# A change to a kernel

A Trainium2 kernel in Tile for eight cores. Each change is traced through the code before it is run; then its result is given, and at the end why.

## The inputs

From the reference program:

~~~python
D_MODEL = 1024
BATCH = 1
SEQ = 256
DEPTH = 2
EPS = 1e-6
HEAD_DIM = 64
ATT_HEADS = 4
ATT_WIDTH = ATT_HEADS * HEAD_DIM
DILATED_PATTERNS = ((128, 1), (512, 4), (2048, 16))
ATT_BLOCK = 128
REL_BUCKETS = 32
REL_MAX_DISTANCE = 2048
GLA_HEADS = 4
GLA_DK = 64
GLA_DV = 128
GLA_RANK = 16
GLA_TAU = 16.0
GLA_CHUNK = 64
CONV_CH = 256
CONV_WIDTH = 3
MIX_WIDTH = ATT_WIDTH + GLA_HEADS * GLA_DV + CONV_CH
SPLIT_SIZES = (ATT_WIDTH, ATT_WIDTH, ATT_WIDTH,
               GLA_HEADS * GLA_DK, GLA_HEADS * GLA_DK,
               GLA_HEADS * GLA_DV, GLA_HEADS * GLA_DV,
               GLA_RANK,
               CONV_CH, CONV_CH, CONV_CH)
IN_COLS = 3 * ATT_WIDTH + 2 * GLA_HEADS * GLA_DK + 2 * GLA_HEADS * GLA_DV + GLA_RANK + 3 * CONV_CH
FFN_DENSE = 2816
N_EXPERTS = 8
TOP_K = 2
FFN_EXPERT = 3584
N_DENSE = (DEPTH + 1) // 2
N_MOE = DEPTH // 2
kernel_name = "hybrid_dilated_gla_shortconv_moe"
_drawn_inputs = setup_float32
def setup_float32(seed: int = 0) -> dict:
    key = jax.random.key(0)
    ks = jax.random.split(key, 20)
    f32 = jnp.float32
    def nrm(k, shape, fan_in):
        return jax.random.normal(k, shape, f32) * fan_in ** -0.5
    def gain(k, shape):
        return 1.0 + 0.02 * jax.random.normal(k, shape, f32)
    return {
        "x": jax.random.normal(ks[0], (BATCH, SEQ, D_MODEL), f32),
        "w_mix_in": nrm(ks[1], (DEPTH, D_MODEL, IN_COLS), D_MODEL),
        "w_mix_out": nrm(ks[2], (DEPTH, MIX_WIDTH, D_MODEL), MIX_WIDTH),
        "g_mix": gain(ks[3], (DEPTH, D_MODEL)),
        "rel_bias": 0.2 * jax.random.normal(ks[4], (REL_BUCKETS, ATT_HEADS), f32),
        "gla_w_gate": nrm(ks[5], (DEPTH, GLA_RANK, GLA_HEADS * GLA_DK), GLA_RANK),
        "gla_b_gate": 0.1 * jax.random.normal(ks[6], (DEPTH, GLA_HEADS * GLA_DK), f32),
        "gla_g_norm": gain(ks[7], (DEPTH, GLA_DV)),
        "conv_w": nrm(ks[8], (DEPTH, CONV_WIDTH, CONV_CH), CONV_WIDTH),
        "g_ffn": gain(ks[9], (DEPTH, D_MODEL)),
        "ffn_w1": nrm(ks[10], (N_DENSE, D_MODEL, FFN_DENSE), D_MODEL),
        "ffn_w3": nrm(ks[11], (N_DENSE, D_MODEL, FFN_DENSE), D_MODEL),
        "ffn_w2": nrm(ks[12], (N_DENSE, FFN_DENSE, D_MODEL), FFN_DENSE),
        "moe_router": nrm(ks[13], (N_MOE, D_MODEL, N_EXPERTS), D_MODEL),
        "moe_w1": nrm(ks[14], (N_MOE, N_EXPERTS, D_MODEL, FFN_EXPERT), D_MODEL),
        "moe_w3": nrm(ks[15], (N_MOE, N_EXPERTS, D_MODEL, FFN_EXPERT), D_MODEL),
        "moe_w2": nrm(ks[16], (N_MOE, N_EXPERTS, FFN_EXPERT, D_MODEL), FFN_EXPERT),
        "g_final": gain(ks[17], (D_MODEL,)),
    }
def setup_float32(seed=0):
    import zlib
    import numpy as np
    out = dict(_drawn_inputs(seed))
    spreads = {}
    factors = {}
    for name, (base, spread) in spreads.items():
        noise = np.random.default_rng([zlib.crc32(name.encode()), seed]).standard_normal(out[name].shape)
        drawn = base * np.exp(spread * noise) if base else spread * noise
        out[name] = __import__('jax').numpy.asarray(drawn.astype(out[name].dtype))
    for name, factor in factors.items():
        out[name] = (out[name] * factor).astype(out[name].dtype)
    return out
def setup_inputs():
    return {k: jnp.asarray(v).astype(jnp.bfloat16) for k, v in setup_float32(0).items()}
~~~

## The kernel

This version passes the check below.

~~~python
import contextlib
import math
import numpy as np
import concourse.bass as bass
from concourse import mybir
F32 = mybir.dt.float32
F16 = mybir.dt.float16
BF = mybir.dt.bfloat16
ACT = mybir.ActivationFunctionType
ALU = mybir.AluOpType
AX = mybir.AxisListType
ENG = mybir.EngineType
GROUP = [list(range(8))]
EPS = 1e-6
CAP = 96
REST = 160
RING = 28
WARM = 6
N_START = 3
N_FFN = 6
N_MIX = 15
MESH = ("core_a", "core_b", "hbm")
PAIR = ("core_a", "core_b")
def input_shard_spec():
    return {
        "w_mix_out": (None, None, MESH),
        "rel_bias": (None, PAIR),
        "gla_w_gate": (None, None, PAIR),
        "gla_b_gate": (None, PAIR),
        "conv_w": (None, None, PAIR),
        "g_ffn": (None, MESH),
        "g_final": (MESH,),
        "ffn_w1": (None, None, MESH),
        "ffn_w3": (None, None, MESH),
        "ffn_w2": (None, MESH, None),
        "moe_router": (None, MESH, None),
        "moe_w1": (None, MESH, None, None),
        "moe_w3": (None, MESH, None, None),
        "moe_w2": (None, MESH, None, None),
    }
def _bucket(d):
    max_exact = 16
    if d < max_exact:
        return d
    r = np.float32(np.log(np.float32(d) / np.float32(max_exact))) / np.float32(math.log(2048 / max_exact))
    return min(max_exact + int(np.float32(r) * np.float32(16)), 31)
def _tables():
    onehot = np.zeros((32, 384), np.float16)
    lnm = np.full((1, 384), -1e30, np.float32)
    for u in range(384):
        d = 255 - u
        if d < 0:
            continue
        m = (1 if d <= 128 else 0) + (1 if d % 4 == 0 else 0) + (1 if d % 16 == 0 else 0)
        if m:
            onehot[_bucket(d), u] = 1
            lnm[0, u] = math.log(m)
    s, t = np.arange(128)[:, None], np.arange(256)[None, :]
    half = np.concatenate([np.eye(128), s < t[:, :128], s <= t % 128], axis=1).astype(np.float16)
    flip = np.eye(128, dtype=np.float32)[::-1].copy()
    return onehot, lnm, half, flip
def kernel(tc, ins, outs):
    nc = tc.nc
    V, A, P, T, S = nc.vector, nc.scalar, nc.gpsimd, nc.tensor, nc.sync
    onehot_np, lnm_np, half_np, flip_np = _tables()
    with contextlib.ExitStack() as st:
        sb = st.enter_context(tc.sbuf_pool(name="sb", bufs=1))
        mw = st.enter_context(tc.sbuf_pool(name="mw", bufs=RING))
        ps = st.enter_context(tc.psum_pool(name="ps", bufs=8))
        st.enter_context(tc.manual_schedule(engines={ENG.PE, ENG.SP, ENG.Activation, ENG.DVE}))
        def tile(name, shape, dt=F32, bufs=1):
            return sb.tile(shape, dt, name=name, tag=name, bufs=bufs)
        def big(dt=F16):
            return sb.tile([128, 2048], dt, name="big", tag="big", bufs=4)
        def big8():
            return big().rearrange("p (r t) -> p r t", r=8)
        def tmp(n=256, p=128):
            return sb.tile([128, 258], F32, name="tmp", tag="tmp", bufs=12)[0:p, 0:n]
        def ring(k):
            return mw.tile([128, 2048], BF, name="w", tag="w").rearrange("p (k f) -> p k f", k=k)
        def spare():
            return mw.tile([128, 2048], F16, name="w16", tag="w")
        def bank(dt=F32):
            return ps.tile([128, 512 if dt == F32 else 1024], dt, name="bank", tag="bank", bufs=8)
        def act(out, in_, func, bias=0.0, scale=1.0):
            return A.activation(out=out, in_=in_, func=func, bias=bias, scale=scale)
        def ts(out, in0, s1, op0, s2=None, op1=None, eng=V):
            if op1 is None:
                return eng.tensor_scalar(out=out, in0=in0, scalar1=s1, scalar2=None, op0=op0)
            return eng.tensor_scalar(out=out, in0=in0, scalar1=s1, scalar2=s2, op0=op0, op1=op1)
        def tt(out, in0, in1, op, eng=V):
            return eng.tensor_tensor(out=out, in0=in0, in1=in1, op=op)
        def stt(out, in0, scalar, in1, op0, op1, eng=V):
            return eng.scalar_tensor_tensor(out=out, in0=in0, scalar=scalar, in1=in1, op0=op0, op1=op1)
        def const(name, arr, dt, q=A):
            t = tile(name, list(arr.shape), dt)
            q.dma_start(out=t[:], in_=nc.inline_tensor(arr, name="tab_" + name)[:, :])
            return t
        def xbuf(name, shape, dt=F16):
            t = tile(name, shape, dt)
            shared.append(t[:])
            return t[:]
        shared = []
        mg = xbuf("xa", [128, 8, 256])
        hTb = hr = xbuf("xb", [128, 8, 256])
        recv = xbuf("xc", [128, 8, 256])
        yr2 = recv[0:80]
        sall = xbuf("sall", [8, 256], BF)
        la = xbuf("la", [128, 8, 18], F32)
        yr = xbuf("yr", [CAP, 8, 128])
        sa = xbuf("sa", [128, 8, 2], F32)
        cc = st.enter_context(tc.collective(replica_groups=GROUP, shared_outs=shared, sems=14))
        sems = list(cc.sems)
        A.preload_act_table_set("natural_log_exp_and_others")
        x_rows = big(BF).rearrange("p (t d) -> p t d", t=2)
        xin = ins["x"][0].rearrange("(t p) d -> p t d", p=128)
        for t in range(2):
            S.dma_start(out=x_rows[:, t, :], in_=xin[:, t, :])
        gm_b = tile("gm_b", [128, 8], BF)
        rb_b = tile("rb_b", [32, 1], BF)
        vec_b = tile("vec_b", [128, 40], BF)
        vec = tile("vec", [128, 40], F32)
        wg = tile("wg", [128, 2, 64], BF)
        bg_b = tile("bg_b", [128, 2], BF)
        with nc.allow_non_contiguous_dma(reason="small vectors"):
            A.dma_start(out=gm_b[:], in_=ins["g_mix"][0].rearrange("(k p) -> p k", p=128))
            half = const("half", half_np, F16)
            P.dma_start(out=wg[64:80], in_=ins["gla_w_gate"].rearrange("l r c -> r l c"))
            for p0 in (0, 64):
                P.dma_start(out=bg_b[p0 : p0 + 64, :], in_=ins["gla_b_gate"].rearrange("l p -> p l"))
            onehot = const("onehot", onehot_np, F16, P)
            P.dma_start(out=rb_b[:], in_=ins["rel_bias"][:, :])
            lnm = const("lnm", lnm_np, F32, P)
        vec2_b = tile("vec2_b", [128, 40], BF)
        vec2 = tile("vec2", [128, 40], F32)
        def small(col, n, src, p0=0, p1=128):
            vec_b_ = vec_b if 10 <= col < 20 else vec2_b
            with nc.allow_non_contiguous_dma(reason="small vectors"):
                S.dma_start(out=vec_b_[p0:p1, col : col + n], in_=src)
        ident, strict, causal = half[:, 0:128], half[:, 128:256], half[:, 256:512]
        pid = S.partition_id()
        j = S.snap(pid // 2)
        par = S.snap(pid % 2)
        offs = {}
        vpid = V.partition_id()
        vpar = V.snap(vpid % 2, min_val=0, max_val=1)
        def load_mix_in(l, gate=None):
            w = tile("wmix", [128, 8, 400], BF)
            wi = ins["w_mix_in"][l].rearrange("(k p) f -> p k f", p=128)
            for dst, even, odd, n in (
                (320, 1344 + 128 * j, 2576 + 64 * j, 64),
                (384, 2304, 2304, 16),
                (0, 768 + 64 * j, 64 * j, 64),
                (64, 1024 + 64 * j, 256 + 64 * j, 64),
                (128, 1792 + 128 * j, 2320 + 64 * j, 64),
                (192, 1856 + 128 * j, 2832 + 64 * j, 64),
                (256, 1280 + 128 * j, 512 + 64 * j, 64),
            ):
                if n == 16:
                    col = even
                else:
                    if dst not in offs:
                        offs[dst] = nc.s_assert_within(S.snap(even * (1 - par) + odd * par), 0, 3024, skip_runtime_bounds_check_because="a column offset of w_mix_in for some core")
                    col = offs[dst]
                load(w[:, :, dst : dst + n], wi[:, :, bass.ds(col, n)], gate)
            return w
        def load_mix_out(l, gate=None):
            w = tile("wout", [128, 8, 128], BF)
            src = ins["w_mix_out"][l]
            load(w[:, 0:8:2], src[256:768, :].rearrange("(r p) d -> p r d", p=128), gate)
            load(w[64:128, 1:8:2], src[0:256, :].rearrange("(r p) d -> p r d", p=64), gate)
            load(w[0:64, 1:8:2], src[768:1024, :].rearrange("(r p) d -> p r d", p=64), gate)
            return w
        def load(dst, src, gate=None):
            d = S.dma_start(out=dst, in_=src)
            if gate is not None:
                tc.add_manual_dep(
                    d.ins, gate.ins.name,
                    mybir.DependencyInfo(mybir.DependencyClass.Sync, mybir.DependencyReason.DATA),
                    reason="paced load",
                )
        def moe_loads():
            while True:
                for g in range(-1, 15):
                    for m, u in ((1, g + 1), (3, g), (2, g - 1)):
                        if 0 <= u < 14:
                            f = slice(256 * u, 256 * u + 256)
                            if m == 2:
                                t = ring(2)
                                yield (m, u), t, ins["moe_w2"][0, 0][f, :].rearrange("(k p) f -> p k f", p=128)
                            else:
                                t = ring(8)
                                src = ins["moe_w1" if m == 1 else "moe_w3"][0, 0][:, f]
                                yield (m, u), t, src.rearrange("(k p) f -> p k f", p=128)
        moe_iter = moe_loads()
        units = {}
        halves = []
        def prefetch(n, gate=None):
            for _ in range(n):
                if not halves:
                    if len(units) == 42:
                        return
                    key, t, src = next(moe_iter)
                    units[key] = t
                    h = t.shape[1] // 2
                    halves.extend([(t[:, 0:h], src[:, 0:h]), (t[:, h:], src[:, h:])])
                load(*halves.pop(0), gate)
        V.memset(vec_b[:], 0.0)
        V.memset(vec2_b[:], 0.0)
        ones16 = tile("ones16", [128, 512], F16)
        V.memset(ones16[:], 1.0)
        eps = tile("eps", [128, 1])
        V.memset(eps[:], EPS)
        onesb = tile("onesb", [128, 128], BF)
        V.memset(onesb[:], 1.0)
        onesf = tile("onesf", [128, 128], F32)
        V.memset(onesf[:], 1.0)
        def warm(n):
            b = bank()
            for _ in range(n):
                T.matmul(b[:], lhsT=ones16[:, 0:128], rhs=ones16[:], start=True, stop=True)
        warm(5)
        identb = tile("identb", [128, 128], BF)
        V.tensor_copy(identb[:], ident)
        gm = tile("gm", [128, 8])
        V.tensor_copy(gm[:], gm_b[:])
        bgf = tile("bgf", [128, 2])
        hn = tile("hn", [128, 2])
        halfneg = tile("halfneg", [128, 1])
        bscr = nc.dram_tensor("bias_rows", [1, 384], F32)
        bh = tmp()
        rb16 = tile("rb16", [32, 1], F16)
        brow_s = tile("brow_s", [1, 384])
        flip = tile("flip", [128, 128])
        def bias_row():
            V.tensor_copy(rb16[:], rb_b[:])
            brow = bank()
            T.matmul(brow[0:1, 0:384], lhsT=rb16[:], rhs=onehot[:], start=True, stop=True)
            tt(brow_s[:], brow[0:1, 0:384], lnm[:], ALU.add)
        wm = [load_mix_in(0), None]
        G, C = slice(0, 64), slice(64, 128)
        cg = tile("cg", [128, 256], F16)
        junk = tile("junk", [128, 1024], BF)
        ssx = tile("ssx", [128, 2])
        A.activation(out=junk[:], in_=x_rows[:, 0, :], func=ACT.Square, accum_out=ssx[:, 0:1])
        A.activation(out=junk[:], in_=x_rows[:, 1, :], func=ACT.Square, accum_out=ssx[:, 1:2])
        hT0 = big8()
        for k in range(8):
            tp = bank(BF)
            for t in range(2):
                T.transpose(tp[:, 128 * t : 128 * t + 128], x_rows[:, t, 128 * k : 128 * k + 128], identb[:])
            if k in (0, 1, 3, 5, 7):
                ts(hT0[:, k, :], tp[:, 0:256], gm[:, k : k + 1], ALU.mult)
            else:
                act(hT0[:, k, :], tp[:, 0:256], ACT.Copy, scale=gm[:, k : k + 1])
        rx = tile("rx", [128, 2])
        act(rx[:], ssx[:], ACT.Ln, bias=eps[:], scale=1.0 / 1024)
        act(rx[:], rx[:], ACT.Exp, scale=-0.5)
        V.tensor_copy(bgf[:], bg_b[:])
        V.memset(hn[:, 0:1], -0.5)
        V.memset(hn[:, 1:2], 0.0)
        V.tensor_copy(halfneg[:], hn[:, bass.ds(vpar, 1)])
        V.memset(cg[C], 1.0)
        dgs = [tmp(128), tmp(128)]
        for t in range(2):
            ts(dgs[t], ident, rx[:, t : t + 1], ALU.mult)
        bias_row()
        xT = tile("xT", [128, 256])
        rbc0 = tmp()
        wdiag = tile("wdiag", [64, 2, 3, 64], F16)
        bias = tile("bias", [128, 256])
        identf = tile("identf", [128, 128])
        def rstd0():
            rb = bank()
            for t in range(2):
                T.matmul(rb[:, 128 * t : 128 * t + 128], lhsT=onesf[:], rhs=dgs[t], start=True, stop=True)
            V.tensor_copy(rbc0, rb[:, 0:256])
            return rbc0
        def extra0():
            V.tensor_copy(vec[:], vec_b[:])
            for l in range(2):
                for i in range(3):
                    c = 14 + 3 * l + i
                    ts(wdiag[:, l, i, :], half[0:64, 0:64], vec[0:64, c : c + 1], ALU.mult, eng=P)
            bflip = bank()
            T.matmul(bflip[:, 0:256], lhsT=flip[:], rhs=bh, start=True, stop=True)
            act(bias[:], bflip[:, 0:256], ACT.Copy)
        def residual0():
            xob = tile("xob", [128, 2, 128], BF)
            V.tensor_copy(xob[:], x_rows[:, :, bass.ds(128 * vpid, 128)])
            tpx = bank(BF)
            for t in range(2):
                T.transpose(tpx[:, 128 * t : 128 * t + 128], xob[:, t, :], identb[:])
            V.tensor_copy(xT[:], tpx[:, 0:256])
            V.tensor_copy(identf[:], ident)
        small(12, 2, ins["gla_g_norm"].rearrange("l p -> p l"))
        small(14, 6, ins["conv_w"].rearrange("l w p -> p (l w)"), 0, 64)
        S.dma_start(out=flip[:], in_=nc.inline_tensor(flip_np, name="tab_flip")[:, :])
        S.dma_start(out=bscr[:, :], in_=brow_s[:])
        wo = [load_mix_out(0), None]
        small(8, 2, ins["g_ffn"].rearrange("l p -> p l"))
        small(20, 1, ins["g_mix"][1, bass.ds(128 * pid, 128)].rearrange("(p o) -> p o", o=1))
        small(21, 1, ins["g_final"].rearrange("(p o) -> p o", o=1))
        small(24, 8, ins["moe_router"][0])
        S.dma_start(out=bh, in_=bass.AP(bscr, 0, [[1, 128], [1, 256]]))
        fw = {}
        for name in ("ffn_w1", "ffn_w3"):
            for h in range(2):
                t = mw.tile([128, 2048], BF, name="w", tag="w")[:, 0:1408].rearrange("p (k f) -> p k f", k=4)
                load(t, ins[name][0, 512 * h : 512 * h + 512, :].rearrange("(k p) f -> p k f", p=128))
                fw[name, h] = t
        fw2 = [ring(2), ring(2)]
        load(fw2[0], ins["ffn_w2"][0, 0:256, :].rearrange("(k p) f -> p k f", p=128))
        load(fw2[1][0:96, 0, :], ins["ffn_w2"][0, 256:352, :])
        prefetch(N_START)
        def gather(pairs):
            got = []
            for d, src_, pat in pairs:
                sem = sems.pop(0)
                got.append((sem, cc.remote_dma_broadcast_einops(d, src_, remote_sem=sem, repeat=pat), d))
            for sem, inc, d in got:
                cc.wait_inc(sem, inc, acquire=[d])
        def alltoall(dst, src_):
            sem = sems.pop(0)
            inc = cc.remote_dma_broadcast_einops(dst, src_, remote_sem=sem, rearrange="R p S f -> S p R f")
            cc.wait_inc(sem, inc, acquire=[dst])
        E36 = math.exp(36.0)
        def mix(l, hT, rstd, rcol, extra=None):
            w = wm[l]
            def proj(c0, m):
                b = bank()
                for k in range(8):
                    T.matmul(b[0:m, 0:256], lhsT=w[:, k, c0 : c0 + m], rhs=hT[:, k, :], start=(k == 0), stop=(k == 7))
                return b
            def blocks(c0):
                b = bank()
                for t in range(2):
                    for k in range(8):
                        T.matmul(
                            b[64 * t : 64 * t + 64, 0:128],
                            lhsT=w[:, k, c0 : c0 + 64],
                            rhs=hT[:, k, 128 * t : 128 * t + 128],
                            start=(k == 0),
                            stop=(k == 7),
                        )
                return b
            up = tile("up", [64, 258], F16)
            P.memset(up[:, 0:2], 0.0)
            pv = bank()
            for k in range(8):
                T.matmul(pv[0:80, 0:256], lhsT=w[:, k, 320:400], rhs=hT[:, k, :], start=(k == 0), stop=(k == 7))
                if k == 5:
                    rbc = rstd()
            pvs = tile("pvs", [80, 256], F16)
            stt(pvs[:], pv[0:80, 0:256], 1.0, rbc[0:80], ALU.mult, ALU.mult)
            rb2 = tmp(128)
            V.tensor_copy(rb2[G], rbc[G, 0:128])
            V.tensor_copy(rb2[C], rbc[C, 128:256])
            pq = blocks(0)
            qa = tile("qa", [128, 128], F16)
            stt(qa[:], pq[:, 0:128], 0.125, rb2, ALU.mult, ALU.mult)
            zb = bank()
            for t, p in ((0, G), (1, C)):
                T.matmul(zb[p, 0:128], lhsT=wg[64:80, l, :], rhs=pvs[64:80, 128 * t : 128 * t + 128], start=True, stop=True)
            az, mz, cum, dd = (tmp(128) for _ in range(4))
            bg = bgf[:, l : l + 1]
            act(az, zb[:, 0:128], ACT.Abs, bias=bg)
            act(az, az, ACT.Exp, scale=-1.0)
            act(az, az, ACT.Ln, bias=1.0)
            pk = blocks(64)
            ts(mz, zb[:, 0:128], bg, ALU.add, 0.0, ALU.min)
            ka = tile("ka", [128, 128], F16)
            stt(ka[:], pk[:, 0:128], 1.0, rb2, ALU.mult, ALU.mult)
            kd = tile("kd", [128, 128], F16)
            V.tensor_copy(kd[C], ka[G])
            pc = proj(128, 128)
            sb_ = bank()
            T.matmul(sb_[:, 0:128], lhsT=qa[C], rhs=kd[C], start=True, stop=True)
            T.matmul(sb_[:, 128:256], lhsT=qa[C], rhs=ka[C], start=True, stop=True)
            sb0 = bank()
            T.matmul(sb0[:, 0:128], lhsT=qa[G], rhs=ka[G], start=True, stop=True)
            vb = [bank(), bank()]
            def values(t):
                for k in range(8):
                    T.matmul(
                        vb[t][:, 0:128],
                        lhsT=hT[:, k, 128 * t : 128 * t + 128],
                        rhs=w[:, k, 256:384],
                        start=(k == 0),
                        stop=(k == 7),
                    )
            values(0)
            V.tensor_tensor_scan(out=cum, data0=mz, data1=az, initial=0.0, op0=ALU.add, op1=ALU.subtract)
            ts(dd, cum, cum[:, 63:64], ALU.subtract, -576.0, ALU.max)
            rd = tile("rd", [128, 1])
            ts(rd[G], cum[G, 127:128], 1.0 / 16, ALU.mult)
            c_sb = tile("c_sb", [128, 256], F32)
            stt(c_sb[:], pc[:, 0:256], 1.0, rbc, ALU.mult, ALU.mult)
            ek, eq, ex, kt, qt = (tmp(128) for _ in range(5))
            act(ek, dd, ACT.Exp, scale=-1.0 / 16)
            act(eq, dd, ACT.Exp, scale=1.0 / 16)
            act(ex[G], cum[G], ACT.Exp, scale=-1.0 / 16, bias=rd[G])
            act(ex[C], cum[C], ACT.Exp, scale=1.0 / 16)
            stt(kt, ek, 1.0 / E36, ka[:], ALU.max, ALU.mult)
            stt(qt, eq, E36, qa[:], ALU.min, ALU.mult)
            kl = tile("kl", [128, 128], F16)
            ql = tile("ql", [128, 128], F16)
            tt(kl[C], ka[G], ex[G], ALU.mult, eng=P)
            tt(ql[C], qa[C], ex[C], ALU.mult, eng=P)
            ab, ab0 = bank(), bank()
            T.matmul(ab0[:, 0:128], lhsT=kt[G], rhs=qt[G], start=True, stop=True)
            T.matmul(ab[:, 0:128], lhsT=kt[C], rhs=qt[C], start=True, stop=True)
            values(1)
            abx = bank()
            T.matmul(abx[:, 0:128], lhsT=kl[C], rhs=ql[C], start=True, stop=True)
            e2 = tmp()
            act(e2, c_sb[:], ACT.Exp, scale=-1.0)
            v_sb = tile("v_sb", [128, 2, 128], F16)
            act(v_sb[:, 0, :], vb[0][:, 0:128], ACT.Copy, scale=rcol()[:, 0:1])
            lg = tile("lg", [128, 384])
            mx = tile("mx", [128, 2])
            sm = tile("sm", [128, 2])
            pr = tile("pr", [128, 384], F16)
            at = tile("at", [128, 384], F16)
            parts = ((0, 0, 256, sb_), (1, 256, 128, sb0))
            def logits():
                for t, c, n, src in parts:
                    V.tensor_tensor_reduce(
                        out=lg[:, c : c + n], in0=src[:, 0:n], in1=bias[:, 256 - n : 256], scale=1.0, scalar=-3e38,
                        op0=ALU.add, op1=ALU.max, accum_out=mx[:, t : t + 1],
                    )
                ts(mx[:], mx[:], -1.0, ALU.mult)
            def probs(i):
                for t, c, n, _ in parts[i : i + 1]:
                    A.activation(
                        out=pr[:, c : c + n], in_=lg[:, c : c + n], func=ACT.Exp, bias=mx[:, t : t + 1], accum_out=sm[:, t : t + 1]
                    )
            if l:
                logits()
            tt(at[:, 0:128], ab0[:, 0:128], causal[:, 0:128], ALU.mult)
            tt(at[:, 128:256], ab[:, 0:128], causal[:, 0:128], ALU.mult)
            V.tensor_copy(at[:, 256:384], abx[:, 0:128])
            tt(up[:, 2:258], c_sb[G], c_sb[C], ALU.mult)
            act(e2, e2, ACT.Ln, bias=1.0)
            if l:
                probs(0)
            act(v_sb[:, 1, :], vb[1][:, 0:128], ACT.Copy, scale=rcol()[:, 1:2])
            if l:
                probs(1)
            act(e2, e2, ACT.Exp, scale=-1.0)
            ob = bank()
            T.matmul(ob[:, 0:128], lhsT=v_sb[:, 0, 0:128], rhs=at[:, 0:128], start=True, stop=True)
            T.matmul(ob[:, 128:256], lhsT=v_sb[:, 1, 0:128], rhs=at[:, 128:256], start=True, stop=False)
            T.matmul(ob[:, 128:256], lhsT=v_sb[:, 0, 0:128], rhs=at[:, 256:384], start=False, stop=True)
            if extra is not None:
                extra()
                logits()
                probs(0)
                probs(1)
            V.reciprocal(out=sm[:], in_=sm[:])
            for t, c, n, _ in parts:
                ts(pr[:, c : c + n], pr[:, c : c + n], sm[:, t : t + 1], ALU.mult)
            osq = tile("osq", [128, 256], BF)
            act(osq[:], ob[:, 0:256], ACT.Square)
            yb = bank()
            for i in range(3):
                T.matmul(yb[G, 0:256], lhsT=wdiag[:, l, i, :], rhs=up[:, i : i + 256], start=(i == 0), stop=(i == 2))
            sqb = bank()
            T.matmul(sqb[:, 0:256], lhsT=onesb[:], rhs=osq[:], start=True, stop=True)
            ptb = bank(F16)
            for i in range(3):
                T.transpose(ptb[:, 128 * i : 128 * i + 128], pr[:, 128 * i : 128 * i + 128], ident)
            pt = tile("pt", [128, 384], F16)
            V.tensor_copy(pt[:], ptb[:, 0:384])
            oa = yb
            T.matmul(oa[C, 0:128], lhsT=v_sb[:, 0, 0:64], rhs=pt[:, 256:384], start=True, stop=True)
            T.matmul(oa[C, 128:256], lhsT=v_sb[:, 0, 0:64], rhs=pt[:, 0:128], start=True, stop=False)
            T.matmul(oa[C, 128:256], lhsT=v_sb[:, 1, 0:64], rhs=pt[:, 128:256], start=False, stop=True)
            sg, rg = tmp(), tmp()
            both = tile("both", [128, 2, 256])
            P.tensor_copy(cg[G], pvs[G, :])
            tt(sg, c_sb[:], e2, ALU.mult, eng=P)
            stt(both[:, 0], ob[:, 0:256], vec[:, 12 + l : 13 + l], sg, ALU.mult, ALU.mult)
            act(rg, sqb[:, 0:256], ACT.Ln, bias=eps[:], scale=1.0 / 128)
            act(rg, rg, ACT.Exp, scale=halfneg[:])
            tt(both[:, 1], yb[:, 0:256], cg[:], ALU.mult)
            mixed = tile("mixed", [128, 256], F16)
            ready = tt(mixed[:], both[:, bass.ds(vpar, 1), :].rearrange("p a t -> p (a t)"), rg, ALU.mult)
            if not l:
                V.tensor_copy(vec2[:], vec2_b[:])
                residual0()
            warm(9 if l else 3)
            return mixed, ready
        def residual(b, t=slice(0, 256)):
            T.matmul(b, lhsT=identf[:], rhs=xT[:, t], start=True, stop=False)
        def outproj(l, mixed, ready, n):
            b = bank()
            residual(b[:, 0:256])
            gather([(mg, mixed[:], "R p f -> S p R f")])
            prefetch(n, ready)
            for k in range(8):
                T.matmul(b[:, 0:256], lhsT=wo[l][:, k, :], rhs=mg[:, k, :], start=False, stop=(k == 7))
            return b
        def share_h(b, gcol, after):
            xg = tile("xg", [128, 256], F16)
            warm(3)
            ts(xg[:], b[:, 0:256], vec2[:, gcol : gcol + 1], ALU.mult)
            sq = tile("sq", [128, 256], BF)
            act(sq[:], b[:, 0:256], ACT.Square)
            sb1 = bank()
            T.matmul(sb1[0:1, 0:256], lhsT=onesb[:, 0:1], rhs=sq[:], start=True, stop=True)
            srow = tile("srow", [1, 256], BF)
            ready = V.tensor_copy(srow[:], sb1[0:1, 0:256])
            V.tensor_copy(xT[:], b[:, 0:256])
            warm(5)
            hT = hTb
            gather([(hT, xg[:], "R p f -> S p R f"), (sall, srow[:], "R p f -> S (R p) f")])
            after(ready)
            rr = tile("rr", [128, 258])
            def rstd(cols=True):
                rb = bank()
                T.matmul(rb[:, 0:256], lhsT=onesb[0:8, :], rhs=sall, start=True, stop=True)
                for t in range(2 if cols else 0):
                    T.matmul(
                        rb[:, 256 + t : 257 + t], lhsT=sall[:, 128 * t : 128 * t + 128], rhs=onesb[0:8, 0:1], start=True, stop=True
                    )
                n = 258 if cols else 256
                act(rr[:, 0:n], rb[:, 0:n], ACT.Ln, bias=eps[:], scale=1.0 / 1024)
                act(rr[:, 0:n], rr[:, 0:n], ACT.Exp, scale=-0.5)
                return rr[:, 0:256]
            return hT, rstd, (lambda: rr[:, 256:258])
        def combine(part, n, ready):
            warm(10)
            alltoall(recv, part)
            prefetch(n, ready)
            b = bank()
            residual(b[:, 0:256])
            for k in range(8):
                T.matmul(b[:, 0:256], lhsT=ident, rhs=recv[:, k, :], start=False, stop=(k == 7))
            return b
        def after_mix0(ready):
            wm[1] = load_mix_in(1, ready)
            wo[1] = load_mix_out(1, ready)
            prefetch(N_FFN, ready)
        mixed, ready = mix(0, hT0, rstd0, lambda: rx, extra=extra0)
        hT, rstd, rcol = share_h(outproj(0, mixed, ready, 3), 8, after_mix0)
        gT = tile("gT", [128, 3, 256], F16)
        rbc = rstd(False)
        fts = ((0, 128), (128, 128), (256, 96))
        pend = None
        for f, (f0, m) in enumerate(fts):
            b1, b3 = bank(), bank()
            for b, w in ((b1, "ffn_w1"), (b3, "ffn_w3")):
                for k in range(8):
                    T.matmul(
                        b[0:m, 0:256], lhsT=fw[w, k // 4][:, k % 4, f0 : f0 + m], rhs=hT[:, k, :], start=(k == 0), stop=(k == 7)
                    )
            a1, a3, s1 = tmp(), tmp(), tmp()
            tt(a1[0:m], b1[0:m, 0:256], rbc[0:m], ALU.mult)
            act(s1[0:m], a1[0:m], ACT.Exp, scale=-1.0)
            act(s1[0:m], s1[0:m], ACT.Ln, bias=1.0)
            act(s1[0:m], s1[0:m], ACT.Exp, scale=-1.0)
            if pend is not None:
                pend()
            tt(a3[0:m], b3[0:m, 0:256], rbc[0:m], ALU.mult)
            tt(a3[0:m], a3[0:m], a1[0:m], ALU.mult)
            def pend(m=m, f=f, s1=s1, a3=a3):
                tt(gT[0:m, f, :], s1[0:m], a3[0:m], ALU.mult)
        pend()
        part = big8()
        pbs = [bank() for _ in range(4)]
        for f0, f1 in ((0, 1), (1, 2), (2, 3)):
            for r in range(8):
                for f in range(f0, f1):
                    m = fts[f][1]
                    T.matmul(
                        pbs[r // 2][:, 256 * (r % 2) : 256 * (r % 2) + 256],
                        lhsT=fw2[f // 2][0:m, f % 2, 128 * r : 128 * r + 128],
                        rhs=gT[0:m, f, :],
                        start=(f == 0 and r % 2 == 0),
                        stop=(f == 2 and r % 2 == 1),
                    )
        for r in range(0, 8, 2):
            dst = part[:, r : r + 2, :].rearrange("p a b -> p (a b)")
            if r % 4 == 0:
                ready = V.tensor_copy(dst, pbs[r // 2][:])
            else:
                act(dst, pbs[r // 2][:], ACT.Copy)
        hT, rstd, rcol = share_h(combine(part, 3, ready), 20, lambda ready: prefetch(N_MIX, ready))
        mixed, ready = mix(1, hT, rstd, rcol)
        wrg = tile("wrg", [128, 8])
        ts(wrg[:], vec2[:, 24:32], vec2[:, 9:10], ALU.mult)
        iota = tile("iota", [128, 256])
        P.iota(iota[:], pattern=[[1, 256]], base=1, channel_multiplier=0, allow_small_or_imprecise_dtypes=True)
        b = outproj(1, mixed, ready, 3)
        xg = tile("xg", [128, 256], F16)
        V.tensor_copy(xT[:], b[:, 0:256])
        act(xg[:], b[:, 0:256], ACT.Copy, scale=vec2[:, 9:10])
        sq = tile("sq", [128, 256], BF)
        act(sq[:], b[:, 0:256], ACT.Square)
        lb = bank()
        for t in range(2):
            T.matmul(lb[:, 9 * t : 9 * t + 8], lhsT=xT[:, 128 * t : 128 * t + 128], rhs=wrg[:], start=True, stop=True)
        for t in range(2):
            T.matmul(lb[:, 9 * t + 8 : 9 * t + 9], lhsT=sq[:, 128 * t : 128 * t + 128], rhs=onesb[:, 0:1], start=True, stop=True)
        tp = bank(F16)
        for t in range(2):
            T.transpose(tp[:, 128 * t : 128 * t + 128], xg[:, 128 * t : 128 * t + 128], ident)
        lp = tile("lp", [128, 18])
        V.tensor_copy(lp[:], lb[:, 0:18])
        xr = tile("xr", [128, 256], F16)
        hr_ready = act(xr[:], tp[:, 0:256], ACT.Copy)
        warm(WARM)
        gather([(la, lp[:], "R p f -> S p R f"), (hr, xr[:], "R p f -> S p R f")])
        ls = tile("ls", [128, 2, 9])
        V.tensor_reduce(
            out=ls[:].rearrange("p a b -> p (a b)"), in_=la.rearrange("p r c -> p c r"), axis=AX.X, op=ALU.add
        )
        r0 = tile("r0", [128, 2])
        act(r0[:], ls[:, :, 8], ACT.Ln, bias=eps[:], scale=1.0 / 1024)
        act(r0[:], r0[:], ACT.Exp, scale=-0.5)
        top = tile("top", [128, 2, 8])
        for t in range(2):
            V.max(out=top[:, t, :], in_=ls[:, t, 0:8])
        logit = ls[:, :, 0:8]
        bc8 = lambda ap: ap.to_broadcast([128, 2, 8])
        sel = tile("sel", [128, 2, 8])
        tt(sel[:], logit, bc8(top[:, :, 1:2]), ALU.is_ge)
        sel16 = tile("sel16", [128, 2, 8], F16)
        V.tensor_copy(sel16[:], sel[:])
        pb = bank()
        T.matmul(pb[:, 0:16], lhsT=strict, rhs=sel16[:].rearrange("p a b -> p (a b)"), start=True, stop=False)
        T.matmul(pb[:, 8:16], lhsT=ones16[:, 0:128], rhs=sel16[:, 0, :], start=False, stop=True)
        T.matmul(pb[0:1, 16:24], lhsT=ones16[:, 0:1], rhs=sel16[:, 0, :], start=True, stop=False)
        T.matmul(pb[0:1, 16:24], lhsT=ones16[:, 0:1], rhs=sel16[:, 1, :], start=False, stop=True)
        pos = tile("pos", [128, 2, 8])
        stt(pos[:], pb[:, 0:16].rearrange("p (a b) -> p a b", a=2), 1.0, sel[:], ALU.add, ALU.mult)
        own = tile("own", [128, 2])
        V.tensor_copy(own[:], pos[:, :, bass.ds(vpid, 1)].rearrange("p a b -> p (a b)"))
        dif = tile("dif", [128, 2, 9])
        def weights_of_experts():
            cmax = tile("cmax", [1, 1])
            V.tensor_reduce(out=cmax[:], in_=pb[0:1, 16:24], axis=AX.X, op=ALU.max)
            V.tensor_copy(cnt[:], cmax[:])
            tt(dif[:, :, 0:8], logit, bc8(top[:, :, 0:1]), ALU.subtract)
            tt(dif[:, :, 8:9], top[:, :, 1:2], top[:, :, 0:1], ALU.subtract)
            tt(dif[:], dif[:], r0[:].unsqueeze(2).to_broadcast([128, 2, 9]), ALU.mult)
            act(dif[:], dif[:], ACT.Exp)
        def weights_of_experts2():
            den = tile("den", [128, 2, 1])
            ts(den[:], dif[:, :, 8:9], 1.0, ALU.add)
            V.reciprocal(out=den[:], in_=den[:])
            tt(wt[:], dif[:, :, 0:8], bc8(den[:]), ALU.mult)
        cnt = tile("cnt", [1, 1], mybir.dt.int32)
        wt = tile("wt", [128, 2, 8])
        def slot_weights(base, c, t):
            sw = tile("sw", [128, 8, max(CAP, 80)], F16, bufs=2)[:, :, 0:c]
            for e in range(8):
                ts(sw[:, e, :], iota[:, base : base + c], pos[:, t, e : e + 1], ALU.is_equal, wt[:, t, e : e + 1], ALU.mult, eng=P)
            return sw
        def flip_weights(sw, c, t, swT):
            b = bank(F16)
            for e in range(8):
                T.transpose(b[0:c, 128 * e : 128 * e + 128], sw[:, e, :], ident)
            dst = swT[0:c, t].rearrange("p e k -> p (e k)")
            if t:
                act(dst, b[0:c, :], ACT.Copy)
            else:
                V.tensor_copy(dst, b[0:c, :])
        def scatter_rows(base, c):
            swT = spare().rearrange("p (t e k) -> p t e k", t=2, e=8)
            for t in range(2):
                flip_weights(slot_weights(base, c, t), c, t, swT)
            return swT
        def moe_pass(base, cap, weights, outs_, aside=()):
            sx = tile("sx", [128, 2, REST], F16)[:, :, 0:cap]
            for t in range(2):
                ts(sx[:, t, :], iota[:, base : base + cap], own[:, t : t + 1], ALU.is_equal, r0[:, t : t + 1], ALU.mult)
            hs = big()[:, 0 : 8 * cap].rearrange("p (a b) -> p a b", a=8)
            per = 512 // cap // 2 * 2
            for r in range(0, 8, per):
                n = min(per, 8 - r)
                b = bank()
                for i in range(n):
                    for t in range(2):
                        T.matmul(
                            b[:, cap * i : cap * i + cap],
                            lhsT=hr[:, r + i, 128 * t : 128 * t + 128],
                            rhs=sx[:, t, :],
                            start=(t == 0),
                            stop=(t == 1),
                        )
                src = b[:, 0 : n * cap].rearrange("p (a b) -> p a b", a=n)
                if r // per % 2 == 0:
                    V.tensor_copy(hs[:, r : r + n, :], src)
                else:
                    act(hs[:, r : r + n, :], src, ACT.Copy)
            slots = [(0, cap)] if cap <= 128 else [(0, cap // 2), (cap // 2, cap // 2)]
            yb = [[bank(), bank()] for _ in slots]
            gets = {}
            n = 2 * cap
            def first(b, w):
                for i in range(2):
                    for k in range(8):
                        T.matmul(
                            b[:, cap * i : cap * i + cap],
                            lhsT=w[:, k, 128 * i : 128 * i + 128],
                            rhs=hs[:, k, :],
                            start=(k == 0),
                            stop=(k == 7),
                        )
            def gate(g):
                b = bank()
                first(b, weights[1, g])
                se = tile("se", [128, 2 * REST], F32, bufs=2)[:, 0:n]
                act(se, b[:, 0:n], ACT.Exp, scale=-1.0)
                act(se, se, ACT.Ln, bias=1.0)
                act(se, se, ACT.Exp, scale=-1.0)
                tt(se, se, b[:, 0:n], ALU.mult)
                return se
            def up_proj(g, se):
                b = bank()
                first(b, weights[3, g])
                ge = tile("ge", [128, 2 * REST], F16, bufs=3)[:, 0:n]
                tt(ge, se, b[:, 0:n], ALU.mult)
                gets[g] = ge.rearrange("p (a b) -> p a b", a=2)
            def second(g):
                for h in range(2):
                    for (c0, c), b in zip(slots, yb):
                        for i in range(2):
                            T.matmul(
                                b[h][0:c, :],
                                lhsT=gets[g][:, i, c0 : c0 + c],
                                rhs=weights[2, g][:, i, 512 * h : 512 * h + 512],
                                start=(g == 0 and i == 0),
                                stop=(g == 13 and i == 1),
                            )
            se = gate(0)
            for g in range(14):
                ahead = gate(g + 1) if g < 13 else None
                if g in aside:
                    aside[g]()
                up_proj(g, se)
                if g:
                    second(g - 1)
                se = ahead
            second(13)
            for (c0, c), b, y in zip(slots, yb, outs_):
                V.tensor_copy(y[:, 0:4, :], b[0][0:c, :].rearrange("p (r d) -> p r d", r=4))
                act(y[:, 4:8, :], b[1][0:c, :].rearrange("p (r d) -> p r d", r=4), ACT.Copy)
        def residual_rows(b):
            for t in range(2):
                T.matmul(
                    b[:, 128 * t : 128 * t + 128], lhsT=xT[:, 128 * t : 128 * t + 128], rhs=identf[:], start=(t == 0), stop=False
                )
        def add_up(b, terms):
            for t in range(2):
                for n, (swT, y, c) in enumerate(terms):
                    for e in range(8):
                        T.matmul(
                            b[:, 128 * t : 128 * t + 128],
                            lhsT=swT[0:c, t, e, :],
                            rhs=y[:, e, :],
                            start=False,
                            stop=(t == 1 and n == len(terms) - 1 and e == 7),
                        )
        gbc = tile("gbc", [128, 128])
        dgf = tile("dgf", [128, 128])
        def final_gain():
            ts(dgf[:], ident, vec2[:, 21:22], ALU.mult)
        def final_gain2():
            b = bank()
            T.matmul(b[:, 0:128], lhsT=onesf[:], rhs=dgf[:], start=True, stop=True)
            act(gbc[:], b[:, 0:128], ACT.Copy)
        sws = []
        def more_weights():
            weights_of_experts2()
            sws.extend(slot_weights(0, CAP, t) for t in range(2))
            sws.append(nc.values_load(cnt[0:1, 0:1], min_val=0, max_val=256))
        swT = big().rearrange("p (t e k) -> p t e k", t=2, e=8)
        prefetch(84, hr_ready)
        ys = tile("ys", [CAP, 8, 128], F16)
        moe_pass(
            0, CAP, units, [ys], {
                1: weights_of_experts,
                2: more_weights,
                4: final_gain,
                5: final_gain2,
                7: lambda: flip_weights(sws[0], CAP, 0, swT),
                10: lambda: flip_weights(sws[1], CAP, 1, swT),
            }
        )
        xb = bank()
        residual_rows(xb)
        warm(5)
        alltoall(yr, ys[:])
        with tc.If(sws[2] < CAP + 1) as fits:
            add_up(xb, [(swT, yr, CAP)])
        with fits.Else():
            again = {}
            for _ in range(42):
                key, t, src = next(moe_iter)
                load(t, src)
                again[key] = t
            ys2 = spare()[0:80].rearrange("p (s f) -> p s f", s=8)
            moe_pass(CAP, REST, again, [ys2[:, :, 0:128], ys2[:, :, 128:256]])
            alltoall(yr2, ys2)
            more = [(scatter_rows(CAP + 80 * n, 80), yr2[:, :, 128 * n : 128 * n + 128], 80) for n in range(2)]
            add_up(xb, more + [(swT, yr, CAP)])
        x2 = xb[:, 0:256].rearrange("p (a b) -> p a b", a=2)
        sp = tile("sp", [128, 2])
        xg2 = tile("xg2", [128, 2, 128], F16)
        for t in range(2):
            A.activation(out=junk[:, 0:128], in_=x2[:, t, :], func=ACT.Square, accum_out=sp[:, t : t + 1])
        tt(xg2[:], x2, gbc[:].unsqueeze(1).to_broadcast([128, 2, 128]), ALU.mult)
        hr2 = mg.rearrange("p r (a d) -> p (r a d)", a=2).rearrange("p (a r d) -> p a r d", a=2, r=8)
        gather([(sa, sp[:], "R p f -> S p R f")] + [(hr2[:, t], xg2[:, t, :], "R p f -> S p R f") for t in range(2)])
        s2 = tile("s2", [128, 2])
        V.tensor_reduce(out=s2[:], in_=sa.rearrange("p r c -> p c r"), axis=AX.X, op=ALU.add)
        act(s2[:], s2[:], ACT.Ln, bias=eps[:], scale=1.0 / 1024)
        act(s2[:], s2[:], ACT.Exp, scale=-0.5)
        of = big(BF).rearrange("p (t d) -> p t d", t=2)
        for t in range(2):
            for h in range(2):
                ts(
                    of[:, t, 512 * h : 512 * h + 512].rearrange("p (r d) -> p r d", r=4),
                    hr2[:, t, 4 * h : 4 * h + 4, :],
                    s2[:, t : t + 1],
                    ALU.mult,
                )
                q = A if h else S
                q.dma_start(
                    out=outs[0][0, 128 * t : 128 * t + 128, 512 * h : 512 * h + 512], in_=of[:, t, 512 * h : 512 * h + 512]
                )
~~~

## The check

Each version is built for the chip and then run in the instruction-level simulator with its race detector on. The run must end, and the outputs must be finite and agree with the reference within bounds. A version can fail by a data race, a semaphore race, a deadlock, NaN or inf, wrong values, a read of memory that it has not written, or a refusal by the build. The simulator fills memory that was never written with NaN and refuses most reads of bytes that still belong to an earlier tile. Tile gives a tile its slot at its first write; tiles of one tag take their slots in the order in which the code first writes them, while other ready work may be reordered; a deadlock over slots is found when the kernel is built.

## Change 1, to the kernel above

~~~diff
--- before.py
+++ after.py
@@ -18,7 +18,7 @@
 WARM = 6
 N_START = 3
 N_FFN = 6
-N_MIX = 15
+N_MIX = 14
 MESH = ("core_a", "core_b", "hbm")
 PAIR = ("core_a", "core_b")
 def input_shard_spec():
@@ -264,7 +264,6 @@
         dgs = [tmp(128), tmp(128)]
         for t in range(2):
             ts(dgs[t], ident, rx[:, t : t + 1], ALU.mult)
-        bias_row()
         xT = tile("xT", [128, 256])
         rbc0 = tmp()
         wdiag = tile("wdiag", [64, 2, 3, 64], F16)
@@ -275,6 +274,9 @@
             for t in range(2):
                 T.matmul(rb[:, 128 * t : 128 * t + 128], lhsT=onesf[:], rhs=dgs[t], start=True, stop=True)
             V.tensor_copy(rbc0, rb[:, 0:256])
+            bias_row()
+            P.dma_start(out=bscr[:, :], in_=brow_s[:])
+            P.dma_start(out=bh, in_=bass.AP(bscr, 0, [[1, 128], [1, 256]]))
             return rbc0
         def extra0():
             V.tensor_copy(vec[:], vec_b[:])
@@ -296,13 +298,11 @@
         small(12, 2, ins["gla_g_norm"].rearrange("l p -> p l"))
         small(14, 6, ins["conv_w"].rearrange("l w p -> p (l w)"), 0, 64)
         S.dma_start(out=flip[:], in_=nc.inline_tensor(flip_np, name="tab_flip")[:, :])
-        S.dma_start(out=bscr[:, :], in_=brow_s[:])
         wo = [load_mix_out(0), None]
         small(8, 2, ins["g_ffn"].rearrange("l p -> p l"))
         small(20, 1, ins["g_mix"][1, bass.ds(128 * pid, 128)].rearrange("(p o) -> p o", o=1))
         small(21, 1, ins["g_final"].rearrange("(p o) -> p o", o=1))
         small(24, 8, ins["moe_router"][0])
-        S.dma_start(out=bh, in_=bass.AP(bscr, 0, [[1, 128], [1, 256]]))
         fw = {}
         for name in ("ffn_w1", "ffn_w3"):
             for h in range(2):
@@ -452,11 +452,14 @@
             T.matmul(ob[:, 0:128], lhsT=v_sb[:, 0, 0:128], rhs=at[:, 0:128], start=True, stop=True)
             T.matmul(ob[:, 128:256], lhsT=v_sb[:, 1, 0:128], rhs=at[:, 128:256], start=True, stop=False)
             T.matmul(ob[:, 128:256], lhsT=v_sb[:, 0, 0:128], rhs=at[:, 256:384], start=False, stop=True)
+            warm(2)
             if extra is not None:
                 extra()
                 logits()
                 probs(0)
                 probs(1)
+                V.tensor_copy(vec2[:], vec2_b[:])
+                residual0()
             V.reciprocal(out=sm[:], in_=sm[:])
             for t, c, n, _ in parts:
                 ts(pr[:, c : c + n], pr[:, c : c + n], sm[:, t : t + 1], ALU.mult)
@@ -467,6 +470,7 @@
                 T.matmul(yb[G, 0:256], lhsT=wdiag[:, l, i, :], rhs=up[:, i : i + 256], start=(i == 0), stop=(i == 2))
             sqb = bank()
             T.matmul(sqb[:, 0:256], lhsT=onesb[:], rhs=osq[:], start=True, stop=True)
+            warm(2)
             ptb = bank(F16)
             for i in range(3):
                 T.transpose(ptb[:, 128 * i : 128 * i + 128], pr[:, 128 * i : 128 * i + 128], ident)
@@ -486,32 +490,40 @@
             tt(both[:, 1], yb[:, 0:256], cg[:], ALU.mult)
             mixed = tile("mixed", [128, 256], F16)
             ready = tt(mixed[:], both[:, bass.ds(vpar, 1), :].rearrange("p a t -> p (a t)"), rg, ALU.mult)
-            if not l:
-                V.tensor_copy(vec2[:], vec2_b[:])
-                residual0()
-            warm(9 if l else 3)
+            warm(7 if l else 5)
             return mixed, ready
-        def residual(b, t=slice(0, 256)):
-            T.matmul(b, lhsT=identf[:], rhs=xT[:, t], start=True, stop=False)
+        H = (slice(0, 128), slice(128, 256))
+        def column_sums(terms):
+            b = [bank(), bank()]
+            for t in range(2):
+                T.matmul(b[t][:, 0:128], lhsT=identf[:], rhs=xT[:, H[t]], start=True, stop=False)
+            yield
+            for t in range(2):
+                for k in range(8):
+                    lhsT, rhs = terms(k)
+                    T.matmul(b[t][:, 0:128], lhsT=lhsT, rhs=rhs[:, H[t]], start=False, stop=(k == 7))
+            yield [x[:, 0:128] for x in b]
         def outproj(l, mixed, ready, n):
-            b = bank()
-            residual(b[:, 0:256])
+            sums = column_sums(lambda k: (wo[l][:, k, :], mg[:, k, :]))
+            next(sums)
             gather([(mg, mixed[:], "R p f -> S p R f")])
             prefetch(n, ready)
-            for k in range(8):
-                T.matmul(b[:, 0:256], lhsT=wo[l][:, k, :], rhs=mg[:, k, :], start=False, stop=(k == 7))
-            return b
+            return next(sums)
         def share_h(b, gcol, after):
             xg = tile("xg", [128, 256], F16)
             warm(3)
-            ts(xg[:], b[:, 0:256], vec2[:, gcol : gcol + 1], ALU.mult)
+            gain = vec2[:, gcol : gcol + 1]
+            ts(xg[:, H[0]], b[0], gain, ALU.mult)
+            act(xg[:, H[1]], b[1], ACT.Copy, scale=gain)
             sq = tile("sq", [128, 256], BF)
-            act(sq[:], b[:, 0:256], ACT.Square)
+            for t in range(2):
+                act(sq[:, H[t]], b[t], ACT.Square)
             sb1 = bank()
             T.matmul(sb1[0:1, 0:256], lhsT=onesb[:, 0:1], rhs=sq[:], start=True, stop=True)
             srow = tile("srow", [1, 256], BF)
             ready = V.tensor_copy(srow[:], sb1[0:1, 0:256])
-            V.tensor_copy(xT[:], b[:, 0:256])
+            for t in range(2):
+                V.tensor_copy(xT[:, H[t]], b[t])
             warm(5)
             hT = hTb
             gather([(hT, xg[:], "R p f -> S p R f"), (sall, srow[:], "R p f -> S (R p) f")])
@@ -531,13 +543,11 @@
             return hT, rstd, (lambda: rr[:, 256:258])
         def combine(part, n, ready):
             warm(10)
+            sums = column_sums(lambda k: (ident, recv[:, k, :]))
+            next(sums)
             alltoall(recv, part)
             prefetch(n, ready)
-            b = bank()
-            residual(b[:, 0:256])
-            for k in range(8):
-                T.matmul(b[:, 0:256], lhsT=ident, rhs=recv[:, k, :], start=False, stop=(k == 7))
-            return b
+            return next(sums)
         def after_mix0(ready):
             wm[1] = load_mix_in(1, ready)
             wo[1] = load_mix_out(1, ready)
@@ -594,10 +604,12 @@
         P.iota(iota[:], pattern=[[1, 256]], base=1, channel_multiplier=0, allow_small_or_imprecise_dtypes=True)
         b = outproj(1, mixed, ready, 3)
         xg = tile("xg", [128, 256], F16)
-        V.tensor_copy(xT[:], b[:, 0:256])
-        act(xg[:], b[:, 0:256], ACT.Copy, scale=vec2[:, 9:10])
         sq = tile("sq", [128, 256], BF)
-        act(sq[:], b[:, 0:256], ACT.Square)
+        for t in range(2):
+            V.tensor_copy(xT[:, H[t]], b[t])
+            act(xg[:, H[t]], b[t], ACT.Copy, scale=vec2[:, 9:10])
+        for t in range(2):
+            act(sq[:, H[t]], b[t], ACT.Square)
         lb = bank()
         for t in range(2):
             T.matmul(lb[:, 9 * t : 9 * t + 8], lhsT=xT[:, 128 * t : 128 * t + 128], rhs=wrg[:], start=True, stop=True)
~~~

### Trace

1. The hunks, in order.
- `N_MIX` 15 to 14: fewer half-tile loads, tag `w`.
- `bias_row()` leaves the preamble (bank, `rb16`, `brow_s`).
- `rstd0` now calls `bias_row()` and issues two P DMAs through DRAM `bscr` into `bh` (tag `tmp`).
- The two matching S DMAs go.
- `mix` gains `warm(2)` after `ob`, and the `vec2` copy with `residual0()` inside `if extra is not None`.
- Another `warm(2)` comes after `sqb`.
- The `if not l` block goes, and the last warm becomes 7 or 5.
- `residual` gives way to `H` and `column_sums` with two banks; `outproj`, `share_h` and `combine` use them.
- The router prologue reads `b[t]` by halves.

2. Loads. The half-tile counts before the final call are 3, 3, 6, 3, 14, 3 = 32, so 16 whole tiles against 33 halves before. With six `ffn` ring tiles that is 22 of 28 slots, so no load here waits for a slot. `prefetch(84, hr_ready)` then ends at `len(units) == 42` with `halves` empty. The `Else` branch calls `next(moe_iter)` 42 times; the generator still stands at the start of its second round. The count closes.

3. Who writes `brow_s`, `bscr` and `bh` before the reads? In `mix(0)` at k = 5, PE issues the two `rb` matmuls, V copies `rbc0`, V copies `rb16` from `rb_b`, PE multiplies into `brow`, and V adds `lnm` into `brow_s`. `P.dma_start(out=bscr[:, :], in_=brow_s[:])` follows, then the read into `bh`. The first reader is `T.matmul(bflip[:, 0:256], lhsT=flip[:], rhs=bh, ...)` in `extra0`, later in the code. Could the second DMA pass the first? The Trainium skill's DMA page says two DMAs on one queue are not ordered and that the completion semaphore must be waited on. Both name `bscr`, so Tile's RAW tracking supplies that wait. Pool is outside the manual schedule, yet the edge still binds it.

4. Does the middle of the `pv` group suffer? `pv` holds its own bank, with k = 0..5 done. `rb` and `brow` are other tiles, and two live tiles never share a bank. Their start flags therefore clear other banks' bits, and k = 6 and 7 still add to `pv`. PE waits for `rb16`, which V writes after `rbc0`, which needs `rb` only; all precede it. No cycle.

5. Could `bh` jam tag `tmp` (12 slots)? First writes run `dgs` 0 and 1, `rbc0`, `bh`, `rb2`, `az`, `mz`, `cum`, `dd`, `ek`, `eq`, `ex`: twelve. `kt`, `qt` and `e2` need three freed. Both `dgs` end at the `rb` matmuls, and `rbc0` ends at the `c_sb` product, which precedes `kt` and `qt` on V and which `e2` reads. `az` and others free as well. `rb2` must take its slot after `bh`, whose DMA needs only `brow_s`, earlier on V than `rb2`. On Pool, `kl` and `ql` may queue behind the DMAs, whose producers do not need them. Closed.

6. Is there a bank deadlock at the first new `warm(2)` for l = 0? `sb_` and `sb0` stay until `logits()`, which needs `bias`, which needs `bflip`, which now stands behind the warm on PE. Live before `ob`: `sb_`, `sb0`, `vb[0]`, `ab0`, `ab`, `vb[1]`, `abx`, seven; `pc` was freed by `c_sb`. `ob` makes at most eight. The warm then needs at most one release: `ab0`, `ab` and `abx` are read by the three `at` writes on V, and `vb` by the `v_sb` copies on A. All stand before `extra()` and need no later PE work. Five can free, so warm, `bflip` and `tpx` fit. A strictly rotating order would have stuck `bflip` already before the change: with seven tiles between, `bflip` would fall on the slot of `sb_`, whose release needs `bflip`. Slots are taken from a free pool, which is what the language describes.

7. The moved `vec2` copy and `residual0()`. V copies `vec2_b` after S's small loads, which stand before the ring loads and need nothing from `mix`. `x_rows` is read through `bass.ds(128 * vpid, 128)` as before, V writes `xob`, PE transposes into a BF bank of matching dtype, and V writes `xT` and `identf`. PE's wait for `xob` sits behind V's `logits()`, which waits on A's `bias`, produced from an earlier PE matmul. No ring closes. The readers of `xT` and `identf`, first in `outproj(0)`, come later.

8. `column_sums`. Bank t is opened by the `identf` matmul with start True over columns 0:128. After the gather come k = 0..7 with start False, all of t = 0 and then all of t = 1, stop at k = 7. Each group has its own bank, so no start can clear the other's bits. The shapes are [128,128] by [128,128], from `mg[:, k, :][:, H[t]]` and `recv[:, k, :][:, H[t]]`. The first `next` yields None and the second the two views. For l = 1, `wo[1]` was set by `after_mix0` before the lambda runs. Does a `residual(` call survive? Only `residual0` and `residual_rows`, different functions.

9. Does opening the residual ahead of `alltoall` in `combine` hurt? `xT` was last written in `share_h`, long before. Banks: four `pbs`, one warm, two sums, seven at most; the `pbs` copies to `part` free theirs. The `recv` reads still follow `wait_inc(..., acquire=[dst])`. Semaphore pops total 14, as provided.

10. Do V and A collide on a sum bank? In `share_h` V reads b[0] while A reads b[1]; then A's Square reads b[0] and V's `xT` copy returns to it. The Trainium skill's PSUM page counts read against read on one bank and quadrant as a collision. Tile's bank tracker serialises same-bank pairs on two engines. The edges follow code order: V gain b0, A square b0, V `xT` b0, with no back edge. In the router prologue V copies then A scales, per half, likewise. `scale=gain` is an fp32 [128,1] operand, legal for ScalarE. Both halves of `xg`, `sq` and `xT` are written before the broadcasts and the `lb` matmuls read them.

11. Arithmetic: the sums keep the same terms and order per column, and the split of `xg` over two engines changes only which engine rounds. No value error appears.

12. Weighing: no certain fault was found. The riskiest new access is the `bscr` round trip on Pool's queue, closed by the tracked dependence between the DMAs; next is the warm bank in step 6, closed by the `at` and `v_sb` reads that precede `extra()`. The forecast is a pass.

Verdict before the run: it passes the check (chance of passing: 87 in 100).

### Result

The version passed the check.

## Why change 1 passed

A near version read memory that it had not written, or went out of bounds:

~~~text
concourse.bass_interp.WorkerFailure: Worker process crashed during simulation: 1 (exit code 1), 2 (exit code 1), 3 (exit code 1), 4 (exit code 1), 5 (exit code 1), 6 (exit code 1), 7 (exit code 1), 8 (exit code 1)
Worker 1 raised RuntimeError: Attempt to read data for sbuf tensor brow_s_167 (id: 36) accessed memory that's uninitialized
(The other workers' errors are in this exception's `raised`, and on stderr.)
~~~

From that version to this one:

~~~diff
--- before.py
+++ after.py
@@ -276,4 +276,6 @@
             V.tensor_copy(rbc0, rb[:, 0:256])
             bias_row()
+            P.dma_start(out=bscr[:, :], in_=brow_s[:])
+            P.dma_start(out=bh, in_=bass.AP(bscr, 0, [[1, 128], [1, 256]]))
             return rbc0
         def extra0():
@@ -308,8 +310,4 @@
                 load(t, ins[name][0, 512 * h : 512 * h + 512, :].rearrange("(k p) f -> p k f", p=128))
                 fw[name, h] = t
-                if h == 0 and name == "ffn_w1":
-                    S.dma_start(out=bscr[:, :], in_=brow_s[:])
-                elif name == "ffn_w1":
-                    S.dma_start(out=bh, in_=bass.AP(bscr, 0, [[1, 128], [1, 256]]))
         fw2 = [ring(2), ring(2)]
         load(fw2[0], ins["ffn_w2"][0, 0:256, :].rearrange("(k p) f -> p k f", p=128))
~~~

The weakest place is the table row's path: `brow_s`, then DRAM `bscr`, then `bh`. The deciding rule comes from the code and the message: Tile takes a dependence from accesses already recorded, so a read that the program reaches before any write has no producer to wait for.

In the passing version `bias_row()` runs inside `rstd0`, during `mix(0, ...)`, where `tt(brow_s[:], brow[0:1, 0:384], lnm[:], ALU.add)` fills the row. The next lines are `P.dma_start(out=bscr[:, :], in_=brow_s[:])` and the load of `bh`. Each finds its writer recorded, and `extra0` reads `bh` later.

The near version had the same `bias_row()` in `rstd0`, but issued `S.dma_start(out=bscr[:, :], in_=brow_s[:])` among the `ffn_w1` loads, which the program reaches before it calls `mix`. The message names `brow_s_167` as uninitialized. It names no instruction, but that DMA is the only reader of `brow_s`, so the tie is firm. Before the change the same S lines stood after a preamble call of `bias_row()`, which protected them.

That waits are needed between the two DMAs is from the Trainium skill's DMA page: sharing a queue does not order them. On a chip the near version would probably send stale bytes into the bias (not run).

The trace in hindsight. Step 3 decided it: it listed the V write of `brow_s`, then the P DMA, then `bh`, then `bflip`, in program order, and used the tracked dependence on `bscr`. Recounted: 3 + 3 + 6 + 3 + 14 + 3 = 32 half loads, 16 + 6 = 22 of 28 slots, twelve first writes of `tmp` through `ex`, at most eight live banks at `ob`, and 14 semaphores. The build and run settle the slot doubts of steps 5 and 6 for Tile and the simulator. Step 5 did not count `sg` and `rg`, which come later; this did no harm.

To carry over. When a producer moves into a function called later, check that every DMA reading its buffer is also reached after that call, since a read recorded before any write gets no wait.
